# A change to a kernel

A Trainium2 kernel in Tile. Each change is traced through the code before it is run; then its result is given, and at the end why.

## The inputs

From the reference program:

~~~python
D_MODEL = 2048
BATCH = 1
SEQ = 1024
DEPTH = 1
GRID_W = 64
CTX_LEN = 256
D_INNER = D_MODEL
W_A = D_INNER // 2
W_B = D_INNER - W_A
HG_HEADS = 8
HG_DK = W_A // HG_HEADS
HG_DV = W_A // HG_HEADS
ML_HEADS = 4
ML_DH = W_B // ML_HEADS
CHUNK = 64
CONV_K = 3
N_IN = 5 * W_A + 5 * W_B + 4 * ML_HEADS
ALPHA = (2 * DEPTH) ** 0.25
BETA = (8 * DEPTH) ** -0.25
LN_EPS = 1e-5
NORM_EPS = 1e-6
kernel_name = "hymba_hgrn2_mlstm_bidir_dit_block"
_first_inputs = setup_inputs
_narrow_inputs = setup_inputs
~~~

The reference program's inputs, by name, type and shape:

~~~text
x: float32 [1, 1024, 2048]
c: float32 [1, 2048]
ctx: float32 [1, 256, 2048]
c_ctx: float32 [2048]
w_mod: float32 [1, 2048, 6144]
b_mod: float32 [1, 6144]
w_in: float32 [1, 2048, 10256]
conv_w: float32 [1, 3, 3, 2048]
conv_b: float32 [1, 2048]
hg_lb: float32 [2, 2, 1024]
ml_gate_b: float32 [1, 4, 4]
hg_norm_w: float32 [1, 1024]
ml_norm_w: float32 [1, 1024]
w_out: float32 [1, 2048, 2048]
ln_g: float32 [1, 2048]
ln_b: float32 [1, 2048]
~~~

## The kernel

This version passes the check below. Parts that the changes do not touch are left out, as marked.

~~~python
from contextlib import nullcontext
import numpy as np
import concourse.bacc as bacc
import concourse.bass as bass
import concourse.tile as tile
from concourse import mybir
from concourse.bass_utils import run_bass_kernel_spmd
F32 = mybir.dt.float32
F32R = mybir.dt.float32r
U8 = mybir.dt.uint8
AF = mybir.ActivationFunctionType
ALU = mybir.AluOpType
PSUM = bass.MemoryType.PSUM
DRAM = bass.MemoryType.DRAM
D = 2048
NT = 1024
NC = 256
KT = 16
P = 128
# ... lines 20 to 23 left out
CMQ, CMK, CMV, CMO, CMZ, CG = 5120, 6144, 7168, 8192, 9216, 10240
ALPHA = 2.0 ** 0.25
LN_EPS = 1e-5
NORM_EPS = 1e-6
GW = 64
PW = GW + 2
def view(t, off, dims):
    return bass.AP(t.tensor, t.offset + off, [list(t.ap[0])] + [list(d) for d in dims])
class Body:
    def __init__(self, tc, nc, a):
        self.tc, self.nc, self.a = tc, nc, a
# ... lines 35 to 45 stand in the diff
        item = [gen, 0]
        self.sides.append(item)
        return item
    def advance(self, item):
        try:
            item[1] = next(item[0]) or 1
        except StopIteration:
            self.sides.remove(item)
    def tick(self):
        for item in list(self.sides):
            if item not in self.sides:
                continue
            item[1] -= 1
            if item[1] <= 0:
                self.advance(item)
    def finish(self, *items):
        for item in items:
            while item is not None and item in self.sides:
                self.advance(item)
    def run(self):
        tc = self.tc
        with tc.tile_pool(name="const", bufs=1) as self.cp, \
                tc.tile_pool(name="hts", bufs=1) as self.hp, \
# ... lines 69 to 75 stand in the diff
                        self.prelude()
                    with tc.tile_pool(name="ph1", bufs=1) as self.mp:
                        self.phase_ctx()
                with tc.tile_pool(name="ph2", bufs=1) as self.mp:
                    self.phase_mlstm()
                with tc.tile_pool(name="ph3", bufs=1) as self.mp:
                    self.phase_hgrn()
            with tc.tile_pool(name="ph4", bufs=1) as self.mp, \
                    tc.tile_pool(name="pso", bufs=8, space=PSUM) as self.psp:
                self.phase_out()
# ... lines 86 to 92 stand in the diff
        self.nhalf = cp.tile([P, 8], F32, name="nhalf")
        nc.vector.memset(self.nhalf, -0.5)
        self.colv = cp.tile([P, P], F32, name="colv")
        self.cwt = cp.tile([P, 16, 9], F32, name="cwt")
        self.lb = cp.tile([P, 16], F32, name="lb")
        self.oml = cp.tile([P, 16], F32, name="oml")
        self.modc = cp.tile([P, 2, 16, 2], F32, name="modc")
        self.ccol = cp.tile([P, 16], F32, name="ccol")
        self.cols = cp.tile([P, 3, 8, 8], F32, name="gcols")
        self.gbias = cp.tile([64, 2], F32, name="gbias")
# ... lines 103 to 108 left out
        self.m0 = cp.tile([64, 1], F32, name="m0")
        self.ctx_ws = cp.tile([P, 2, 8], F32, name="ctx_ws")
# ... lines 111 to 117 left out
    def vectors(self):
        nc, a, mp = self.nc, self.a, self.mp
# ... lines 120 to 130 left out
        p0 = self.mx()
# ... lines 132 to 137 left out
        p1 = self.mx()
        nc.tensor.transpose(p1[:, 0:P], r1, self.ident)
        nc.vector.tensor_copy(view(self.cwt, 0, [[9, 16]]), self.colv[:, 112:128])
        nc.vector.tensor_copy(view(self.cwt, 1, [[1, 8], [9, 16]]),
                              p1[:, 0:P].rearrange("p (b r) -> p b r", r=16))
        l0 = view(self.colv, 80, [[16, 2], [1, 8]])
        l1 = view(self.colv, 88, [[16, 2], [1, 8]])
        m = mp.tile([P, 2, 8], F32, name="lb_m")
        e0 = mp.tile([P, 2, 8], F32, name="lb_e0")
        e1 = mp.tile([P, 2, 8], F32, name="lb_e1")
        nc.vector.tensor_tensor(out=m, in0=l0, in1=l1, op=ALU.max)
        nc.vector.tensor_tensor(out=e0, in0=l0, in1=m, op=ALU.subtract)
        nc.vector.tensor_tensor(out=e1, in0=l1, in1=m, op=ALU.subtract)
        nc.scalar.activation(out=e0, in_=e0, func=AF.Exp)
        nc.scalar.activation(out=e1, in_=e1, func=AF.Exp)
        nc.vector.tensor_tensor(out=m, in0=e0, in1=e1, op=ALU.add)
        nc.vector.reciprocal(out=m, in_=m)
# ... lines 155 to 161 stand in the diff
            parts = []
            n2 = nk // 2
            if deep:
                free = [f"hh0{i}" for i in range(8)] + [f"hl0{i}" for i in range(8)]
                n = self.wslot
                self.wslot += 1
                raw = self.hp.tile([P, nk, wd], F32, tag=free[n % 4], name=self.nm("wraw"))
                hi = self.hp.tile([P, nk, wd], F32R, tag=free[4 + n % 6], name=self.nm("whi"))
                lo = self.hp.tile([P, nk, wd], F32R, tag=free[10 + n % 6], name=self.nm("wlo"))
                (c0, w), = cols
                nc.sync.dma_start(out=raw, in_=src[k0 * P:(k0 + nk) * P, c0:c0 + w]
                                  .rearrange("(k p) n -> p k n", p=P))
# ... lines 174 to 180 stand in the diff
                                  .rearrange("(k p) n -> p k n", p=P))
                off += w
            for s in range(2):
                hi = self.wp.tile([P, n2, wd], F32R, tag="whi", bufs=3, name=self.nm("whi"))
                lo = self.wp.tile([P, n2, wd], F32R, tag="wlo", bufs=3, name=self.nm("wlo"))
                r = raw[:, s * n2:(s + 1) * n2, :]
                nc.scalar.copy(hi, r)
                nc.vector.tensor_tensor(out=lo, in0=r, in1=hi.bitcast(F32), op=ALU.subtract)
                parts += [(hi[:, i, :], lo[:, i, :]) for i in range(n2)]
        return parts
    def mm3(self, o, hi, lo, xh, xl, start, stop, wst):
        mm = self.nc.tensor.matmul
        if wst:
            mm(o, hi, xh, start=start, stop=False, skip_group_check=True)
            mm(o, hi, xl, start=False, stop=False, skip_group_check=True)
            mm(o, lo, xh, start=False, stop=stop, skip_group_check=True)
        else:
            mm(o, xh, hi, start=start, stop=False, skip_group_check=True)
            mm(o, xh, lo, start=False, stop=False, skip_group_check=True)
            mm(o, xl, hi, start=False, stop=stop, skip_group_check=True)
    def unit_a(self, c0, done, halves=(0, 1)):
        ps = {b: self.pj([P, 512]) for b in halves}
        for kg in range(2):
            parts = self.weights(self.a["w_in"], [(c0, P)], kg * 8, 8)
            for b in halves:
                for kk in range(8):
                    k = kg * 8 + kk
                    self.mm3(ps[b], *parts[kk], *self.xht(k, b), k == 0, k == KT - 1, True)
                    if kk == 3:
                        self.tick()
                if kg == 1:
                    done(b, ps[b])
                self.tick()
    def unit_b(self, cols, done):
        ps = [self.pj([P, 2, 256]) for _ in range(4)]
        for kg in range(4):
            parts = self.weights(self.a["w_in"], cols, kg * 4, 4)
            for b in range(4):
                for kk in range(4):
                    k = kg * 4 + kk
                    xh, xl = self.xht(k, b // 2)
                    for j in range(2):
                        t0 = (b % 2) * 256 + j * P
                        self.mm3(ps[b][:, j, :], *parts[kk], xh[:, t0:t0 + P], xl[:, t0:t0 + P],
                                 k == 0 and j == 0, k == KT - 1, False)
                if kg == 3:
                    done(b, ps[b])
                self.tick()
    def ctx_step(self, ps, kind, c0, kg):
        parts = self.weights(self.a["w_in"], [(c0, 256)], kg * 4, 4)
        for kk in range(4):
            self.ctx_mm(ps, kind, *parts[kk], kg * 4 + kk)
    def ctx_mm(self, ps, kind, hi, lo, k):
        xh, xl = self.cht(k)
        for j in range(2):
            s = slice(j * P, (j + 1) * P)
            first, last = k == 0 and j == 0, k == KT - 1
            if kind == "a":
                self.mm3(ps[:, j, :], hi[:, s], lo[:, s], xh, xl, first, last, True)
            else:
                self.mm3(ps[:, j, :], hi, lo, xh[:, s], xl[:, s], first, last, False)
    def ctx_unit(self, kind, c0, done):
        ps = self.pj([P, 2, 256])
        for kg in range(4):
            self.ctx_step(ps, kind, c0, kg)
            if kg == 3:
                done(ps)
            self.tick()
    def cht(self, k):
        return self.cth[k // 2][:, k % 2, :], self.ctl[k // 2][:, k % 2, :]
    def xht(self, k, b):
        return self.hth[b][k // 2][:, k % 2, :], self.htl[b][k // 2][:, k % 2, :]
    def alloc_ht(self, b):
        self.hth[b] = [self.hp.tile([P, 2, 512], F32R, tag=f"hh{b}{k}", name=self.nm("hh")) for k in range(8)]
        self.htl[b] = [self.hp.tile([P, 2, 512], F32R, tag=f"hl{b}{k}", name=self.nm("hl")) for k in range(8)]
    def prelude(self):
        nc, a, mp = self.nc, self.a, self.mp
        cr = mp.tile([32, P], F32, name="c_rows")
        cs = mp.tile([32, P], F32, name="c_sig")
        with self.tc.high_priority():
            nc.scalar.dma_start(out=cr[0:16], in_=a["c"].rearrange("o (r p) -> (o r) p", p=P))
            nc.scalar.dma_start(out=cr[16:32], in_=a["c_ctx"].rearrange("(r p) -> r p", p=P))
            nc.scalar.dma_start(out=self.ident, in_=a["k_ident"])
            nc.scalar.activation(out=cs, in_=cr, func=AF.Sigmoid)
# ... lines 265 to 285 stand in the diff
        self.alloc_ht(1)
        self.cth = [t[:, :, 256:512] for t in self.hth[1]]
        self.ctl = [t[:, :, 256:512] for t in self.htl[1]]
        xa = []
        for i in range(2):
            xt = [self.hp.tile([P, 1024], F32, tag=f"hh0{i * 2 + s}", name=self.nm("cx")) for s in range(2)]
            for s in range(2):
                nc.scalar.dma_start(out=xt[s], in_=a["ctx"][i * P:(i + 1) * P, s * 1024:(s + 1) * 1024])
            self.ln_norm(xt)
            xa.append(xt)
# ... lines 296 to 340 stand in the diff
        pc = self.mx()
        for j in range(4):
            nc.tensor.matmul(pc[:, j * 2:j * 2 + 2], rows[:, j * P:(j + 1) * P], self.comb,
                             start=True, stop=True)
        dst = self.modc[:, :, 2 * e:2 * e + 2, :]
        nc.vector.tensor_tensor(out=dst, in0=pc[:, 0:8].rearrange("p (c j s) -> p c j s", j=2, s=2),
                                in1=view(self.colv1, 2 * e, [[16, 2], [1, 2], [0, 2]]), op=ALU.add)
    def gate_gen(self):
        nc, a, mp = self.nc, self.a, self.mp
        for u in range(8):
            acc = mp.tile([P, 256], F32, tag="m_bc", bufs=3, name=self.nm("gate_acc"))
            c0 = 2 * D + u * 256
            for kg in range(4):
                with self.tc.high_priority():
                    raw = self.wp.tile([P, 4, 256], F32, tag="wraw", bufs=2, name=self.nm("wraw"))
                    nc.sync.dma_start(out=raw, in_=a["w_mod"][kg * 512:(kg + 1) * 512, c0:c0 + 256]
                                      .rearrange("(k p) n -> p k n", p=P))
                    for kk in range(4):
                        col = self.ccol[:, kg * 4 + kk:kg * 4 + kk + 1]
                        if kg == 0 and kk == 0:
                            nc.vector.tensor_scalar(out=acc, in0=raw[:, kk, :], scalar1=col, scalar2=None,
                                                    op0=ALU.mult)
                        else:
                            nc.vector.scalar_tensor_tensor(out=acc, in0=raw[:, kk, :], scalar=col, in1=acc,
                                                           op0=ALU.mult, op1=ALU.add)
                yield 8
            row = mp.tile([1, 256], F32, tag="m_bc", bufs=3, name=self.nm("gate_row"))
            nc.gpsimd.dma_start(out=row, in_=a["b_mod"][:, c0:c0 + 256])
            pg = self.mx()
# ... lines 370 to 372 left out
    def ln_norm(self, xt):
        nc, mp = self.nc, self.mp
# ... lines 375 to 383 left out
        for t in xt:
            nc.vector.tensor_scalar(out=t, in0=t, scalar1=mv[:, 0:1], scalar2=rs, op0=ALU.subtract, op1=ALU.mult)
    def ln_kp(self, xa, kp, which, hi, lo):
        nc, mp = self.nc, self.mp
        pt = self.mx()
        per = 16 // len(xa[0])
        for kk in range(2):
# ... lines 391 to 394 left out
        raw = mp.tile([P, 2, 256], F32, tag="h_raw", bufs=2, name=self.nm("h_raw"))
        for kk in range(2):
            k = kp * 2 + kk
            sc, sh = self.modc[:, 1, k, which:which + 1], self.modc[:, 0, k, which:which + 1]
            src = pt[:, kk * 256:(kk + 1) * 256]
            if kk == 0:
                nc.vector.tensor_scalar(out=raw[:, kk, :], in0=src, scalar1=sc, scalar2=sh,
                                        op0=ALU.mult, op1=ALU.add)
            else:
                nc.scalar.activation(out=raw[:, kk, :], in_=src, func=AF.Identity, scale=sc, bias=sh)
        nc.scalar.copy(hi, raw)
        (nc.vector if which or kp % 2 else nc.gpsimd).tensor_tensor(out=lo, in0=raw, in1=hi.bitcast(F32), op=ALU.subtract)
    def lat_load(self, i, xa):
        nc, mp = self.nc, self.mp
        for j in range(2):
            xt = mp.tile([P, D], F32, tag="xt", bufs=2, name=self.nm("xt"))
# ... lines 411 to 413 left out
            xa.append([xt])
            yield
    def lat_gen(self, i, xa):
        b, o = i // 2, (i % 2) * 256
        for kp in range(8):
            self.ln_kp(xa, kp, 0, self.hth[b][kp][:, :, o:o + 256], self.htl[b][kp][:, :, o:o + 256])
            yield
    def gates_gen(self, banks, T, ctx):
        nc, mp = self.nc, self.mp
# ... lines 423 to 434 left out
        for bi, ps in enumerate(banks):
            gs = mp.tile([32, 512], F32, tag="g_sb" if ctx else "m_t1", bufs=1 if ctx else 2, name=self.nm("g_sb"))
            nc.scalar.copy(gs[:, :step], ps[0:32, :step])
            for i, dst in ((0, li), (1, lf)):
                pg = self.mx()
# ... lines 440 to 442 left out
                rev = view(dst[32:64], T - 1 - bi * step, [[-1, step]])
                nc.scalar.activation(out=rev, in_=pg[32:64, :step], func=AF.Identity,
                                     bias=self.gbias[32:64, i:i + 1])
            yield
# ... lines 447 to 449 left out
        V.scalar_tensor_tensor(out=t1, in0=t2, scalar=1.0, in1=t1, op0=ALU.subtract, op1=ALU.subtract)
        nc.scalar.activation(out=t2, in_=t2, func=AF.Ln)
        yield
        V.tensor_tensor(out=t2, in0=t2, in1=t1, op=ALU.subtract)
        V.scalar_tensor_tensor(out=lf, in0=lf, scalar=0.0, in1=t2, op0=ALU.min, op1=ALU.subtract)
        nc.gpsimd.memset(t1, 1.0)
        if nch > 1:
            nc.gpsimd.memset(view(t1, 0, [[CH, nch]]), 0.0)
        V.tensor_tensor_scan(out=b, data0=t1, data1=lf, initial=0.0, op0=ALU.mult, op1=ALU.add)
        yield
        V.tensor_tensor_scan(out=m, data0=lf, data1=li, initial=0.0 if ctx else self.m0,
                             op0=ALU.add, op1=ALU.max)
        V.tensor_tensor(out=li, in0=li, in1=b, op=ALU.subtract)
        V.tensor_tensor(out=b, in0=b, in1=m, op=ALU.subtract)
        yield
# ... lines 465 to 471 left out
        V.tensor_tensor(out=w, in0=a3, in1=view(nml, 0, [[1, nch], [0, CH]]), op=ALU.add)
        V.tensor_scalar(out=t1, in0=t1, scalar1=0.0, scalar2=None, op0=ALU.min)
        def natural(dst, src, func, scale=1.0):
            nc.scalar.activation(out=dst[0:32], in_=src[0:32], func=func, scale=scale)
            nc.scalar.activation(out=view(dst[32:64], T - 1, [[-1, T]]), in_=src[32:64], func=func, scale=scale)
        natural(t2, t1, AF.Exp)
        if ctx:
            V.tensor_copy(self.m0, m[:, T - 1:T])
            yield
            pg = self.mx()
            for j in range(2):
                nc.tensor.transpose(pg[:, j * 64:(j + 1) * 64], t2[:, j * P:(j + 1) * P], self.ident[0:64, 0:64])
            V.tensor_copy(view(self.ctx_ws, 0, [[8, 2], [4, 2], [1, 4]]),
                          view(pg, 0, [[64, 2], [32, 2], [1, 4]]))
            return
        yield
# ... lines 488 to 501 left out
        yield
        V.tensor_tensor(out=n3, in0=n3, in1=view(mpv, 0, [[1, nch], [0, CH]]), op=ALU.add)
# ... lines 504 to 506 left out
        for qi, src in enumerate((an, t2, en)):
            yield
            pg = self.mx()
            for c in range(nch):
                nc.tensor.transpose(pg[:, c * 64:(c + 1) * 64], src[:, c * P:(c + 1) * P],
                                    self.ident[0:64, 0:64])
            V.tensor_copy(view(self.cols, qi * 64, [[8, nch], [4, 2], [1, 4]]),
                          view(pg, 0, [[64, nch], [32, 2], [1, 4]]))
    def gates_mm(self, b):
        ps = self.pj([P, 512])
        for k in range(KT):
            xh, xl = self.xht(k, b)
            self.nc.tensor.matmul(ps[0:32, :], self.wg[:, k, :], xh, start=(k == 0), stop=False)
            self.nc.tensor.matmul(ps[0:32, :], self.wg[:, k, :], xl, start=False, stop=(k == KT - 1))
            if k % 6 == 5:
# ... lines 522 to 529 stand in the diff
            def f(ps):
                ks[h] = self.side(self.ctx_k(h, ps))
# ... lines 532 to 551 stand in the diff
            if h == 2:
                self.finish(*lat)
                lat = [self.side(self.chain([], self.lat_load(1, xa[1]), self.lat_gen(1, xa[1]),
                                            self.lat_load(2, xa[2]), self.lat_gen(2, xa[2]),
                                            self.lat_load(3, xa[3])))]
            self.ctx_unit("a", CFF + h * P, lambda ps, h=h: fs.append(self.side(self.ctx_f(h, 0, ps))))
            self.ctx_unit("a", CFB + h * P, lambda ps, h=h: fs.append(self.side(self.ctx_f(h, 1, ps))))
            def i_done(ps, h=h):
                self.finish(*fs)
                fs.clear()
                fs.append(self.side(self.ctx_i(h, ps)))
            self.ctx_unit("b", CI + h * P, i_done)
        self.finish(*lat)
        lat = self.side(self.lat_gen(3, xa[3]))
        gb0 = self.gates_mm(0)
        self.finish(*fs)
        self.early = {}
        for c0 in (CMQ, CMQ + P, CMK):
            self.unit_a(c0, lambda b, ps, c0=c0: self.early.__setitem__(c0, ps), (0,))
        self.finish(lat)
        self.gbanks = [gb0, self.gates_mm(1)]
    def ctx_k(self, h, ps):
        nc, mp = self.nc, self.mp
        V = nc.vector
        kk = mp.tile([P, 2, NC], F32, tag="c_k", name=self.nm("c_k"))
        for j in range(2):
            ch = 8 + h * 2 + j
            pad = mp.tile([P, NC + 2], F32, tag="c_pad", bufs=2, name=self.nm("c_pad"))
            V.memset(pad[:, 0:1], 0.0)
            V.memset(pad[:, NC + 1:NC + 2], 0.0)
            nc.scalar.copy(pad[:, 1:NC + 1], ps[:, j, :])
            acc = mp.tile([P, NC], F32, tag="c_acc", name=self.nm("c_acc"))
            V.tensor_scalar(out=acc, in0=pad[:, 0:NC], scalar1=self.cwt[:, ch, 3:4],
                            scalar2=self.colv[:, 48 + ch:49 + ch], op0=ALU.mult, op1=ALU.add)
            for tap in (1, 2):
                V.scalar_tensor_tensor(out=acc, in0=pad[:, tap:tap + NC], scalar=self.cwt[:, ch, 3 + tap:4 + tap],
                                       in1=acc, op0=ALU.mult, op1=ALU.add)
            sg = mp.tile([P, NC], F32, tag="c_sg", name=self.nm("c_sg"))
            nc.scalar.activation(out=sg, in_=acc, func=AF.Sigmoid)
            V.scalar_tensor_tensor(out=kk[:, j, :], in0=acc, scalar=1.0 / 16.0, in1=sg,
                                   op0=ALU.mult, op1=ALU.mult)
            yield
        yield
        kt = mp.tile([P, 2, 256], F32, tag="c_kt", bufs=2, name=self.nm("c_kt"))
        self.c_kt = getattr(self, "c_kt", {})
        self.c_kt[h] = kt
        pt = self.mx()
        for c in range(2):
            for j in range(2):
                nc.tensor.transpose(pt[:, (c * 2 + j) * P:(c * 2 + j + 1) * P],
                                    kk[:, j, c * P:(c + 1) * P], self.ident)
        nc.scalar.copy(kt, pt.rearrange("p (c n) -> p c n", n=256))
    def ctx_v(self, h, psv):
        nc, mp = self.nc, self.mp
        kt = self.c_kt[h]
        for d in range(2):
            vw = mp.tile([P, 2, 257], F32, tag="c_vw", bufs=2, name=self.nm("c_vw"))
            for c in range(2):
                col = self.ctx_ws[:, c, d * 4 + h:d * 4 + h + 1]
                nc.vector.tensor_scalar(out=vw[:, c, 0:256], in0=psv[:, c, :], scalar1=col,
                                        scalar2=None, op0=ALU.mult)
                nc.vector.tensor_copy(vw[:, c, 256:257], col)
            yield
            for j in range(2):
                pu = self.mx()
                for c in range(2):
                    nc.tensor.matmul(pu[:, 0:257], kt[:, c, j * P:(j + 1) * P], vw[:, c, :],
                                     start=(c == 0), stop=(c == 1))
                st = mp.tile([P, 257], F32, tag="c_st", bufs=2, name=self.nm("c_st"))
                nc.scalar.copy(st, pu[:, 0:257])
                nc.gpsimd.dma_start(out=self.d_ms[h, d, j], in_=st)
                yield
    def ctx_f(self, h, d, ps):
        nc, mp = self.nc, self.mp
        V = nc.vector
        for j in range(2):
            hc = d * 8 + h + j
            f = mp.tile([P, NC], F32, tag="c_f", bufs=2, name=self.nm("c_f"))
# ... lines 630 to 632 left out
            pr = mp.tile([P, NC + 1], F32, tag="c_pr", name=self.nm("c_pr"))
            one = 0 if d == 1 else NC
            V.memset(pr[:, one:one + 1], 1.0)
            if d == 1:
                V.tensor_tensor_scan(out=pr[:, 1:NC + 1], data0=f, data1=f, initial=1.0,
                                     op0=ALU.mult, op1=ALU.min)
                ex = pr[:, 0:NC]
            else:
                rf = view(f, NC - 1, [[-1, NC]])
                V.tensor_tensor_scan(out=view(pr, NC - 1, [[-1, NC]]), data0=rf, data1=rf,
                                     initial=1.0, op0=ALU.mult, op1=ALU.min)
                ex = pr[:, 1:NC + 1]
            kd = mp.tile([P, NC], F32, tag="c_kd", bufs=2, name=self.nm("c_kd"))
            V.tensor_scalar(out=kd, in0=f, scalar1=-1.0, scalar2=1.0, op0=ALU.mult, op1=ALU.add)
            V.tensor_tensor(out=kd, in0=kd, in1=ex, op=ALU.mult)
            yield
            pt = self.mx()
# ... lines 650 to 652 left out
            nc.scalar.copy(kt, pt[:, 0:256].rearrange("p (c n) -> p c n", n=P))
            self.kds[h + j, d] = kt
    def ctx_i(self, h, psv):
        nc, mp = self.nc, self.mp
        v = mp.tile([P, 2, 256], F32, tag="c_v", name=self.nm("c_v"))
        nc.scalar.copy(v, psv)
        yield
        for j in range(2):
            pu = self.mx()
# ... lines 662 to 666 left out
            nc.scalar.copy(st, pu[:, 0:256].rearrange("p (d n) -> p d n", n=P))
            nc.gpsimd.dma_start(out=self.d_hs[h + j].rearrange("d p n -> p d n"), in_=st)
            yield
    def phase_mlstm(self):
        nc, mp = self.nc, self.mp
# ... lines 672 to 674 left out
        for h in range(MH):
            self.mlstm_head(h)
            if h == 0:
                self.gside = self.side(self.gate_gen())
        self.finish(self.tail)
        self.finish(self.gside)
    def mlstm_head(self, h):
        nc, mp = self.nc, self.mp
# ... lines 683 to 688 left out
        def qk(which, j):
            pads = {}
            def done(b, ps):
                if not pads:
                    self.finish(*convs)
                    if which == 0 and j == 0:
                        self.finish(self.tail)
# ... lines 696 to 699 left out
                    nc.gpsimd.memset(view(pad, PW, [[PW, 16], [PW - 1, 2]]), 0.0)
                pad = pads[0]
                nc.scalar.copy(pad[:, 1 + b * 8:9 + b * 8, 1:65], ps.rearrange("p (r w) -> p r w", w=GW))
                pads[b + 1] = True
                if len(pads) == 3:
                    convs[:] = [self.side(self.conv_gen(which, h * 2 + j, j, pad, alloc(which)))]
            return done
        c0 = (CMQ + h * 256, CMK + h * 256)
        if h == 0:
            gg = self.side(self.gates_gen(self.gbanks, NT, False))
        for which in range(2):
# ... lines 711 to 720 left out
            if h == 0 and which == 0:
                self.finish(gg)
        self.finish(*convs[:0])
        sg = self.side(self.chain(convs, self.scores_gen(st)))
        v1 = mp.tile([P, 8, 257], F32, tag="m_v", name=self.nm("m_v"))
        nc.gpsimd.memset(v1[:, :, 256:257], 1.0)
        self.unit_b([(CMV + h * 256, 256)],
                    lambda b, ps: nc.scalar.copy(v1[:, b * 2:b * 2 + 2, 0:256], ps))
        self.finish(sg)
        hs = mp.tile([P, 8, 256], F32, tag="m_kh", name=self.nm("m_h"))
        sw = self.side(self.sweep_gen(h, st, v1, hs))
# ... lines 732 to 749 left out
        self.finish(sw)
        self.tail = self.side(self.my_gen(h, hs))
    def chain(self, items, *gens):
        for it in list(items):
            while it in self.sides:
                yield
        yield
        for gen in gens:
            yield from gen
    def conv_gen(self, which, ch, j, pad, dst):
        nc, mp = self.nc, self.mp
        V = nc.vector
        ch = which * 8 + ch
        for hb in range(2):
            acc = mp.tile([P, 8, GW], F32, tag="m_t1", bufs=2, name=self.nm("m_acc"))
            for tap in range(9):
                dy, dx = tap // 3, tap % 3
                src = pad[:, hb * 8 + dy:hb * 8 + dy + 8, dx:dx + GW]
                wc = self.cwt[:, ch, tap:tap + 1]
                if tap == 0:
                    V.tensor_scalar(out=acc, in0=src, scalar1=wc, scalar2=self.colv[:, 48 + ch:49 + ch],
                                    op0=ALU.mult, op1=ALU.add)
                else:
                    V.scalar_tensor_tensor(out=acc, in0=src, scalar=wc, in1=acc, op0=ALU.mult, op1=ALU.add)
                if tap in (2, 5):
                    yield
# ... lines 776 to 780 left out
            yield
    def scores_gen(self, st):
        nc, mp = self.nc, self.mp
# ... lines 784 to 787 left out
        for g in range(2):
            pt = self.mx()
            for c in range(4):
                cc = (g * 4 + c) * P
                for j in range(2):
                    nc.tensor.matmul(pt[:, c * P:(c + 1) * P], k[:, j, cc:cc + P], q[:, j, cc:cc + P],
                                     start=(j == 0), stop=(j == 1))
            nc.scalar.copy(sc[:, g * 4:g * 4 + 4, :], pt.rearrange("p (c t) -> p c t", t=P))
            yield
        for c2 in range(4):
            pt = self.mx()
            for c in range(2):
                for j in range(2):
                    cc = (c2 * 2 + c) * P
                    nc.tensor.transpose(pt[:, (c * 2 + j) * P:(c * 2 + j + 1) * P], k[:, j, cc:cc + P],
                                        self.ident)
            nc.scalar.copy(kt[:, c2 * 2:c2 * 2 + 2, :], pt.rearrange("p (c n) -> p c n", n=256))
            yield
    def sweep_gen(self, h, st, v1, hs):
        nc, mp = self.nc, self.mp
# ... lines 808 to 810 left out
        for d in range(2):
            t = mp.tile([P, 2, 257], F32, tag=f"m_cn{d}", name=self.nm("m_cn"))
            nc.gpsimd.dma_start(out=t, in_=self.d_ms[h, d].rearrange("j p n -> p j n"))
            cn.append(t)
            t = mp.tile([P, 8], F32, tag=f"m_dec{d}", name=self.nm("m_dec"))
            nc.gpsimd.dma_start(out=t, in_=self.d_dec[d * 32 + h:d * 32 + h + 1, :].to_broadcast([P, 8]))
            dec.append(t)
        def prep(step, d):
# ... lines 819 to 825 left out
            V.scalar_tensor_tensor(out=w, in0=bc[:, 0, :], scalar=self.cols[:, 0, c, ci:ci + 1],
# ... lines 827 to 883 left out
    def put_y(self, pt, scale, gate, yt, r0, g, tag, n):
        nc, mp = self.nc, self.mp
        nc.vector.scalar_tensor_tensor(out=yt, in0=pt, scalar=scale, in1=gate, op0=ALU.mult, op1=ALU.mult)
        hl = []
        for i in range(2):
            hl.append(mp.tile([P, 512], F32R, tag=tag, bufs=n, name=self.nm("yhl")))
# ... lines 890 to 894 left out
        nc, mp = self.nc, self.mp
# ... lines 896 to 906 left out
        nc, mp = self.nc, self.mp
# ... lines 908 to 915 left out
    def hgrn_head(self, h):
        nc, mp = self.nc, self.mp
        V = nc.vector
        T = NT
# ... lines 920 to 924 left out
                st["kk"] = mp.tile([P, 2, T], F32, tag="h_kk", name=self.nm("h_kk"))
# ... lines 926 to 937 left out
                V.tensor_scalar(out=st["kk"][:, d, s], in0=fv, scalar1=-1.0, scalar2=1.0,
                                op0=ALU.mult, op1=ALU.add)
# ... lines 940 to 952 left out
        def z_done(b, ps):
            if not zt:
                self.finish(*turns)
                zt.append(mp.tile([P, T], F32, tag="h_z", name=self.nm("h_z")))
# ... lines 957 to 961 left out
        self.tail = self.side(self.hout_gen(h, st, v, zt[0]))
    def v_gen(self, v, vt, b):
        yield
        pt = self.mx()
        for c in range(4):
            cc = b * 4 + c
            self.nc.tensor.transpose(pt[:, c * P:(c + 1) * P], vt[:, cc * P:(cc + 1) * P], self.ident)
        self.nc.scalar.copy(v[:, b * 4:b * 4 + 4, :], pt.rearrange("p (c t) -> p c t", t=P))
    def levels_gen(self, st):
        nc, mp = self.nc, self.mp
        V = nc.vector
        T = NT
        qq, kk, ff = st["qq"], st["kk"], st["ff"]
        sc = mp.tile([P, T], F32, tag="h_sc", name=self.nm("h_sc"))
        st["sc"] = sc
        def kmix(lv, g):
            B = 1 << lv
            km = mp.tile([P, 512], F32, tag="h_t2", bufs=3, name=self.nm("h_km"))
            nc.scalar.copy(view(km, 0, [[2 * B, 512 // (2 * B)], [B, 2], [1, B]]),
                           view(kk, g * 512, [[2 * B, 512 // (2 * B)], [T + B, 2], [1, B]]))
# ... lines 982 to 985 left out
        def tiles(kms, rhs, n):
            pt = self.mx()
            p3 = pt[:, 0:8 * n].rearrange("p (c t) -> p c t", t=n)
            for c in range(8):
                cc = (c % 4) * P
                for j in range(NQ):
                    q0 = j * TW
                    nc.tensor.matmul(p3[q0:q0 + TW, c, :], kms[c // 4][:, cc + q0:cc + q0 + TW], rhs(c * P, j),
                                     start=True, stop=True, skip_group_check=True)
            return p3
        kss = []
        for g in range(2):
            s = slice(g * 512, (g + 1) * 512)
            ks = mp.tile([P, 512], F32, tag="h_t1", bufs=2, name=self.nm("h_ks"))
            V.tensor_tensor(out=ks, in0=kk[:, 0, s], in1=kk[:, 1, s], op=ALU.add)
            kss.append(ks)
        yield
        p3 = tiles(kss, lambda o, j: qq[:, 0, o + j * TW:o + (j + 1) * TW], TW)
        nc.scalar.copy(scd, p3)
# ... lines 1005 to 1009 left out
        yield
        for lv in range(7):
# ... lines 1012 to 1014 left out
            if 2 * B <= TW:
                p3 = tiles(kms, lambda o, j: view(qq, o + j * TW, [[2 * B, TW // (2 * B)], [T + B, 2], [1, B]]), TW)
            else:
                def other(o, j):
                    t = (j * TW // B ^ 1) * B
                    return view(qq, o + t + (T if t & B else 0), [[1, B]])
                p3 = tiles(kms, other, B)
            for g in range(2):
                o = g * 512
                fk = view(ff, o + T + B, [[2 * B, np_], [-(T + B), 2], [0, B]])
                kv = view(kk, o, dimg)
# ... lines 1026 to 1028 left out
                fq = view(ff, o + B, [[2 * B, np_], [T - B, 2], [0, B]])
                qv = view(qq, o, dimg)
                V.tensor_tensor(out=qv, in0=qv, in1=fq, op=ALU.mult)
                fe = view(ff, o, [[T, 2], [2 * B, np_]])
                fo = view(ff, o + B, [[T, 2], [2 * B, np_]])
                V.tensor_tensor(out=fe, in0=fe, in1=fo, op=ALU.mult)
            if 2 * B <= TW:
                V.copy_predicated(out=scd, mask=view(self.lvl, lv * TW, [[0, 8], [1, TW]]), data=p3)
            else:
                for q0 in range(0, P, B):
                    t = q0 ^ B
                    nc.scalar.copy(s3[q0:q0 + B, :, t:t + B], p3[q0:q0 + B])
            if 2 * B == TW:
                for q0 in range(0, P, TW):
                    nc.scalar.copy(s3[q0:q0 + TW, :, q0:q0 + TW], scd[q0:q0 + TW])
            yield 2
        for d, g in ((0, 0), (1, 1), (0, 1), (1, 0)):
            pt = self.mx()
            for c in range(4):
                cc = (g * 4 + c) * P
                nc.tensor.transpose(pt[:, c * P:(c + 1) * P], kk[:, d, cc:cc + P], self.ident)
            nc.scalar.copy(kk[:, d, g * 512:(g + 1) * 512], pt)
            if (d, g) == (1, 1):
                yield
    def hout_gen(self, h, st, v, zt):
        nc, mp = self.nc, self.mp
        V = nc.vector
        T = NT
        qq, kk, ff, sc = st["qq"], st["kk"], st["ff"], st["sc"]
        S = []
        for d in range(2):
            sa = mp.tile([P, 8, P], F32, tag=f"h_S{d}", name=self.nm("h_S"))
            nc.gpsimd.dma_start(out=sa[:, 0 if d == 0 else 7, :], in_=self.d_hs[h, d])
            S.append(sa)
        yield
        for d, g in ((0, 0), (1, 1), (0, 1), (1, 0)):
            pu = self.mx()
            for c in range(4):
                cc = (g * 4 + c) * P
                nc.tensor.matmul(pu[:, c * P:(c + 1) * P], kk[:, d, cc:cc + P], v[:, g * 4 + c, :],
                                 start=True, stop=True)
            for i in range(4):
# ... lines 1071 to 1074 left out
                V.scalar_tensor_tensor(out=S[d][:, nx, :], in0=S[d][:, c, :],
                                       scalar=view(ff, (1 - d) * T + c * P, [[1, 1]]),
                                       in1=pu[:, (c % 4) * P:(c % 4 + 1) * P], op0=ALU.mult, op1=ALU.add)
            if d == 1:
                yield
        pos = []
        for g in range(2):
            po = self.mx()
            for c in range(4):
                cc = g * 4 + c
                o = po[:, c * P:(c + 1) * P]
                nc.tensor.matmul(o, sc[:, cc * P:(cc + 1) * P], v[:, cc, :], start=True, stop=False)
                nc.tensor.matmul(o, qq[:, 1, cc * P:(cc + 1) * P], S[0][:, cc, :], start=False, stop=False)
                nc.tensor.matmul(o, qq[:, 0, cc * P:(cc + 1) * P], S[1][:, cc, :], start=False, stop=True)
            pos.append(po)
        ys = []
        for g in range(2):
# ... lines 1092 to 1099 left out
            V.tensor_tensor(out=y, in0=po.rearrange("p (c t) -> p c t", t=P), in1=view(ss, 0, [[1, 4], [0, P]]),
                            op=ALU.mult)
            ys.append(y)
        yield 2
        for g in range(2):
            pt = self.mx()
# ... lines 1106 to 1109 left out
            yield
    def phase_out(self):
        nc, a, mp = self.nc, self.a, self.mp
        self.yh = [[None] * 8 for _ in range(2)]
        self.yl = [[None] * 8 for _ in range(2)]
        self.order = [4, 5, 6, 7, 0, 1, 2, 3]
        for b in range(2):
            for i, kp in enumerate(self.order):
                hi = self.hp.tile([P, 2, 512], F32R, tag=f"hh{b}{i}", name=self.nm("yh"))
                lo = self.hp.tile([P, 2, 512], F32R, tag=f"hl{b}{i}", name=self.nm("yl"))
                for p, t in ((0, hi), (1, lo)):
                    nc.gpsimd.dma_start(out=t, in_=self.d_y[p, kp * 256:(kp + 1) * 256, b * 512:(b + 1) * 512]
                                      .rearrange("(k p) t -> p k t", p=P))
                self.yh[b][kp], self.yl[b][kp] = hi, lo
        for t0, n in ((0, 4), (4, 2), (6, 2)):
            self.out_group(t0, n, t0 == 6)
    def out_group(self, t0, n, last):
        nc, a, mp = self.nc, self.a, self.mp
        V = nc.vector
        wd, nu = 512, D // 512
        res = [mp.tile([P, D], F32, tag="res", bufs=4, name=self.nm("res")) for _ in range(n)]
        for i in range(n):
            nc.scalar.dma_start(out=res[i], in_=a["x"][(t0 + i) * P:(t0 + i + 1) * P, :])
        st = [mp.tile([P, nu, 6], F32, tag="o_st", bufs=4, name=self.nm("o_st")) for _ in range(n)]
# ... lines 1134 to 1138 left out
        for u in range(nu):
            c0 = u * wd
            gb = mp.tile([P, wd], F32, tag="o_gb", bufs=2, name=self.nm("o_gb"))
            nc.gpsimd.dma_start(out=gb, in_=self.d_gate[:, c0:c0 + wd].to_broadcast([P, wd]))
            def evac(i, p, u=u, c0=c0, gb=gb):
                rv = res[i][:, c0:c0 + wd]
                t = mp.tile([P, wd], F32, tag="o_t", bufs=2, name=self.nm("o_t"))
# ... lines 1146 to 1150 left out
            self.out_unit(t0, n, c0, wd, evac, last and u == nu - 1)
        if not last:
            self.out_norm(t0, n, last, res, st, nu, range(n))
    def out_norm(self, t0, n, last, res, st, nu, tiles):
        nc, a, mp = self.nc, self.a, self.mp
# ... lines 1156 to 1164 left out
        for q in range(4):
# ... lines 1166 to 1173 left out
            for i in tiles:
# ... lines 1175 to 1182 left out
                else:
                    V.scalar_tensor_tensor(out=rv, in0=rv, scalar=mv[:, 0:1], in1=lg,
                                           op0=ALU.subtract, op1=ALU.mult)
# ... lines 1186 to 1191 left out
    def out_unit(self, t0, n, c0, wd, done, stagger):
        banks = [self.pj([P, wd]) for _ in range(n)]
        ks_all = [k for kp in self.order for k in (2 * kp, 2 * kp + 1)]
        ng = KT // 2
        parts = {}
# ... lines 1197 to 1199 left out
        for kg, b in steps:
            ks = ks_all[kg * 2:kg * 2 + 2]
            if kg not in parts:
                parts[kg] = self.weights(self.a["w_out"], [(c0, wd)], ks[0], 2, t0 >= 4)
            t = (t0 + b) * P
            for kk, k in enumerate(ks):
                yh = self.yh[t // 512][k // 2][:, k % 2, t % 512:t % 512 + P]
                yl = self.yl[t // 512][k // 2][:, k % 2, t % 512:t % 512 + P]
                self.mm3(banks[b], *parts[kg][kk], yh, yl, k == ks_all[0], k == ks_all[-1], False)
            if kg == ng - 1:
                done(b, banks[b])
def constants():
    ident = np.eye(P, dtype=np.float32)
    s = np.arange(P)[:, None]
    t = np.arange(P)[None, :]
    s0, t0 = s % 32, t[:, 0:32]
# ... lines 1216 to 1224 stand in the diff
            for r in range(4):
                sel[(i * 2 + d) * 4 + r, i, d * 32 + r] = 1.0
                sel[16 + (i * 2 + d) * 4 + r, i, d * 32 + r] = 1.0
    return {"k_ident": ident, "k_lvl": lvl, "k_mbias": mb, "k_comb": comb, "k_sel": sel}
def body(tc, nc, **a):
    Body(tc, nc, a).run()
_CONST = constants()
_SHAPES = {"x": (NT, D), "c": (1, D), "ctx": (NC, D), "c_ctx": (D,), "w_mod": (D, 3 * D), "b_mod": (1, 3 * D),
           "w_in": (D, N_IN), "conv_w": (1, 3, 3, D), "conv_b": (1, D), "hg_lb": (2, 2, 1024),
           "ml_gate_b": (1, 4, 4), "hg_norm_w": (1, 1024), "ml_norm_w": (1, 1024), "w_out": (D, D),
           "ln_g": (1, D), "ln_b": (1, D)}
def kernel(**inputs):
    arrays = {n: np.ascontiguousarray(np.asarray(inputs[n]).reshape(s)) for n, s in _SHAPES.items()}
# ... lines 1238 to 1251 left out
    return np.asarray(r.results[0]["out_0_dram"]).reshape(1, NT, D)
~~~

## The check

Each version is built for the chip and then run in the instruction-level simulator with its race detector on. The run must end, and the outputs must be finite and agree with the reference within bounds. A version can fail by a data race, a semaphore race, a deadlock, NaN or inf, wrong values, a read of memory that it has not written, or a refusal by the build. The simulator fills memory that was never written with NaN and refuses most reads of bytes that still belong to an earlier tile. Tile gives a tile its slot at its first write; tiles of one tag take their slots in the order in which the code first writes them, while other ready work may be reordered; a deadlock over slots is found when the kernel is built. The race detector takes semaphore waits and drains, with what follows from them, as order. Queue order serves between TensorE's matmuls and transposes, except in the row-tile case below; on another engine it does not order a compute instruction's write after an earlier compute instruction's read, whatever the distance. It also counts as data races, when nothing orders them, two engines on one PSUM bank and 32-partition quadrant, reads included; two matmuls from different row tiles of one tiling mode into one bank and quadrant; and two Pool instructions in which different Q7 cores both read or both write the same 16 partitions, the cores being counted from each operand's start partition. A wait on an engine's compute instruction covers its earlier compute instructions. Most reads of SBUF or PSUM bytes last written under another tensor's name are refused, padding included.

## Change 1, to the kernel above

~~~diff
--- before.py
+++ after.py
@@ -35,11 +35,15 @@
         self.n = 0
         self.sides = []
         self.wslot = 0
+        self.nmx = 0
+        self.mx3 = False
     def nm(self, s):
         self.n += 1
         return f"{s}_{self.n}"
     def mx(self):
-        return self.psm.tile([P, 512], F32, tag="mx", name=self.nm("mx"))
+        self.nmx += 1
+        tag, bufs = ("mx3", 1) if self.mx3 and self.nmx % 3 == 0 else ("mx", 2)
+        return self.psm.tile([P, 512], F32, tag=tag, bufs=bufs, name=self.nm("mx"))
     def pj(self, shape):
         return self.psp.tile(shape, F32, tag="pj", name=self.nm("pj"))
     def side(self, gen):
@@ -69,7 +73,7 @@
                 tc.tile_pool(name="wts", bufs=1) as self.wp, \
                 tc.tile_pool(name="dr", bufs=1, space=DRAM) as self.dp:
             with tc.tile_pool(name="psp", bufs=5, space=PSUM) as self.psp, \
-                    tc.tile_pool(name="psm", bufs=3, space=PSUM) as self.psm:
+                    tc.tile_pool(name="psm", bufs=2, space=PSUM) as self.psm:
                 self.setup()
                 with tc.tile_pool(name="wgp", bufs=1) as self.gp:
                     with tc.tile_pool(name="ph1a", bufs=1) as self.mp:
@@ -86,7 +90,7 @@
     def setup(self):
         nc, a, cp, dp = self.nc, self.a, self.cp, self.dp
         self.ident = cp.tile([P, P], F32, name="ident")
-        self.comb = cp.tile([4, 2], F32, name="comb")
+        self.comb = cp.tile([P, 2], F32, name="comb")
         nc.gpsimd.dma_start(out=self.comb, in_=a["k_comb"])
         self.ones = cp.tile([P, 1], F32, name="ones")
         nc.vector.memset(self.ones, 1.0)
@@ -155,7 +159,7 @@
         nc.vector.tensor_tensor(out=view(self.lb, 0, [[8, 2], [1, 8]]), in0=e0, in1=m, op=ALU.mult)
         nc.vector.tensor_scalar(out=self.oml, in0=self.lb, scalar1=-1.0, scalar2=1.0,
                                 op0=ALU.mult, op1=ALU.add)
-    def weights(self, src, cols, k0, nk, deep=False, ahead=True):
+    def weights(self, src, cols, k0, nk, deep=False, ahead=True, pool=None):
         nc = self.nc
         wd = sum(w for _, w in cols)
         with self.tc.high_priority() if ahead else nullcontext():
@@ -174,7 +178,10 @@
                 nc.scalar.copy(hi, raw)
                 nc.vector.tensor_tensor(out=lo, in0=raw, in1=hi.bitcast(F32), op=ALU.subtract)
                 return [(hi[:, i, :], lo[:, i, :]) for i in range(nk)]
-            raw = self.wp.tile([P, nk, wd], F32, tag="wraw", bufs=2, name=self.nm("wraw"))
+            if pool is None:
+                raw = self.wp.tile([P, nk, wd], F32, tag="wraw", bufs=2, name=self.nm("wraw"))
+            else:
+                raw = pool.tile([P, nk, wd], F32, tag="praw", bufs=6, name=self.nm("wraw"))
             off = 0
             for c0, w in cols:
                 nc.sync.dma_start(out=raw[:, :, off:off + w], in_=src[k0 * P:(k0 + nk) * P, c0:c0 + w]
@@ -265,21 +272,18 @@
             nc.vector.tensor_tensor(out=cs, in0=cs, in1=cr, op=ALU.mult)
             pc = self.mx()
             nc.tensor.transpose(pc[:, 0:32], cs, self.ident[0:32, 0:32])
-            cc = mp.tile([P, 2, 16], F32, name="c_cols")
-            nc.vector.tensor_copy(cc, pc[:, 0:32].rearrange("p (b r) -> p b r", r=16))
-            ch = mp.tile([P, 16, 4], F32R, name="c_parts")
-            nc.scalar.copy(view(ch, 0, [[2, 2], [4, 16]]), cc)
-            nc.vector.tensor_tensor(out=view(ch, 1, [[2, 2], [4, 16]]), in0=cc,
-                                    in1=view(ch, 0, [[2, 2], [4, 16]]).bitcast(F32), op=ALU.subtract)
-        nc.vector.tensor_copy(self.ccol, cc[:, 0, :])
+            ch = mp.tile([P, 16, 32], F32, name="c_pad32")
+            nc.gpsimd.memset(ch, 0.0)
+            nc.vector.tensor_copy(view(ch, 0, [[1, 2], [32, 16]]), pc[:, 0:32].rearrange("p (b r) -> p b r", r=16))
+        nc.vector.tensor_copy(self.ccol, pc[:, 0:16])
         self.wg = self.gp.tile([P, 16, 32], F32R, name="wg")
         gr = mp.tile([P, 16, 16], F32, name="wg_raw")
         nc.scalar.dma_start(out=gr, in_=a["w_in"][:, CG:CG + 16].rearrange("(k p) n -> p k n", p=P))
         hi, lo = self.wg[:, :, 0:16], self.wg[:, :, 16:32]
         nc.scalar.copy(hi, gr)
         nc.vector.tensor_tensor(out=lo, in0=gr, in1=hi.bitcast(F32), op=ALU.subtract)
-        units = [self.pj([P, 2, 256]) for _ in range(4)]
-        gp = self.pj([P, 512])
+        units = [self.pj([P, 2, 256]) for _ in range(5)]
+        units.append(self.psm.tile([P, 2, 256], F32, tag="mx3", bufs=1, name=self.nm("mx")))
         rows = self.adaln_cols(0, ch)
         self.vectors()
         self.hth, self.htl = [None, None], [None, None]
@@ -296,45 +300,38 @@
         for e in range(9):
             if 0 < e < 8:
                 rows = self.adaln_cols(e, ch)
-            for h in range(2 if e else 0):
+            for h in range(3 if e else 0):
                 k0 = 2 * e - 2
-                parts = self.weights(a["w_in"], [(CMK + h * 256, 256), (CMV + h * 256, 256)], k0, 2, ahead=False)
+                parts = self.weights(a["w_in"], [(CMK + h * 256, 256), (CMV + h * 256, 256)], k0, 2, ahead=False,
+                                     pool=mp)
                 for kk in range(2):
                     hi, lo = parts[kk]
                     for i, kind in enumerate("ab"):
                         s = slice(i * 256, (i + 1) * 256)
                         self.ctx_mm(units[h * 2 + i], kind, hi[:, s], lo[:, s], k0 + kk)
-            for k in (2 * e - 2, 2 * e - 1) if e else ():
-                xh, xl = self.cht(k)
-                nc.tensor.matmul(gp[0:32, 0:256], self.wg[:, k, :], xh, start=(k == 0), stop=False)
-                nc.tensor.matmul(gp[0:32, 0:256], self.wg[:, k, :], xl, start=False, stop=(k == KT - 1))
             if e < 8:
                 self.adaln_mod(e, rows)
                 self.ln_kp(xa, e, 1, self.cth[e], self.ctl[e])
         self.first = units
-        self.first_g = gp
     def adaln_cols(self, e, ch):
         nc, a, mp = self.nc, self.a, self.mp
         ps = self.mx()
         for kp in range(8):
-            raw = self.hp.tile([P, 2, 512], F32, tag=f"hl0{self.wslot % 8}", name=self.nm("am_raw"))
+            tag = (["hl0%d" % i for i in range(8)] + ["hh0%d" % i for i in range(4, 8)])[self.wslot % 12]
             self.wslot += 1
+            raw = self.hp.tile([P, 2, 512], F32, tag=tag, name=self.nm("am_raw"))
             for sec in range(2):
                 c0 = sec * D + e * 256
                 nc.sync.dma_start(out=raw[:, :, sec * 256:(sec + 1) * 256],
                                   in_=a["w_mod"][kp * 256:(kp + 1) * 256, c0:c0 + 256]
                                   .rearrange("(k p) n -> p k n", p=P))
-            hi = mp.tile([P, 2, 512], F32R, tag="am_hi", bufs=5, name=self.nm("am_hi"))
-            lo = mp.tile([P, 2, 512], F32R, tag="am_lo", bufs=5, name=self.nm("am_lo"))
-            nc.scalar.copy(hi, raw)
-            eng = nc.vector
-            eng.tensor_tensor(out=lo, in0=raw, in1=hi.bitcast(F32), op=ALU.subtract)
             for kk in range(2):
                 k = kp * 2 + kk
-                nc.tensor.matmul(ps[0:4, :], ch[:, k, :], hi[:, kk, :], start=(k == 0), stop=False)
-                nc.tensor.matmul(ps[0:4, :], ch[:, k, :], lo[:, kk, :], start=False, stop=(k == KT - 1))
-        rows = mp.tile([4, 512], F32, tag="mod_rows", bufs=2, name=self.nm("mod_rows"))
-        nc.vector.tensor_copy(rows, ps[0:4, :])
+                o = 32 * (k % 4)
+                nc.tensor.matmul(ps[o:o + 32, :], ch[:, k, :], raw[:, kk, :], start=(k < 4), stop=(k >= KT - 4),
+                                 skip_group_check=True)
+        rows = mp.tile([P, 512], F32, tag="mod_rows", bufs=2, name=self.nm("mod_rows"))
+        nc.vector.tensor_copy(rows, ps)
         return rows
     def adaln_mod(self, e, rows):
         nc = self.nc
@@ -522,8 +519,15 @@
                 self.tick()
         return ps
     def phase_ctx(self):
+        nc = self.nc
         self.alloc_ht(0)
-        g = self.side(self.gates_gen([self.first_g], NC, True))
+        self.mx3 = True
+        gp = self.mx()
+        for k in range(KT):
+            xh, xl = self.cht(k)
+            nc.tensor.matmul(gp[0:32, 0:256], self.wg[:, k, :], xh, start=(k == 0), stop=False)
+            nc.tensor.matmul(gp[0:32, 0:256], self.wg[:, k, :], xl, start=False, stop=(k == KT - 1))
+        g = self.side(self.gates_gen([gp], NC, True))
         ks, vs = {}, {}
         prev = {}
         def k_done(h):
@@ -532,20 +536,16 @@
             return f
         def v_done(h):
             def f(ps):
-                self.finish(g, ks[h], prev.get(h))
-                prev[h + 1] = self.side(self.ctx_v(h, ps))
+                prev[h + 1] = self.side(self.chain([i for i in (g, ks[h], prev.get(h)) if i], self.ctx_v(h, ps)))
             return f
-        k_done(0)(self.first[0])
-        self.tick()
-        k_done(1)(self.first[2])
-        self.tick()
-        v_done(0)(self.first[1])
-        v_done(1)(self.first[3])
+        for h in range(3):
+            k_done(h)(self.first[h * 2])
+            v_done(h)(self.first[h * 2 + 1])
+            self.tick()
         xa = [[] for _ in range(4)]
         lat = [self.side(self.chain([], self.lat_load(0, xa[0]), self.lat_gen(0, xa[0])))]
-        for h in (2, 3):
-            self.ctx_unit("a", CMK + h * 256, k_done(h))
-            self.ctx_unit("b", CMV + h * 256, v_done(h))
+        self.ctx_unit("a", CMK + 3 * 256, k_done(3))
+        self.ctx_unit("b", CMV + 3 * 256, v_done(3))
         self.kds = {}
         fs = []
         for h in range(0, HH, 2):
@@ -1216,9 +1216,9 @@
     lvl = np.stack([((s0 // (2 * B) == t0 // (2 * B)) & (s0 // B != t0 // B)) for B in (1, 2, 4, 8, 16)],
                    axis=1).astype(np.float32)
     mb = np.stack([np.where(s <= t, 0.0, -1e30), np.where(s >= t, 0.0, -1e30)], axis=1).astype(np.float32)
-    comb = np.zeros((4, 2), np.float32)
-    comb[0:2, 0] = 1.0
-    comb[2:4, 1] = 1.0
+    comb = np.zeros((P, 2), np.float32)
+    comb[0::32, 0] = 1.0
+    comb[1::32, 1] = 1.0
     sel = np.zeros((32, 2, 64), np.float32)
     for i in range(2):
         for d in range(2):
~~~

### Trace

Step 1. The hunks in order.
- `mx()`: counter `nmx`, flag `mx3`. With the flag on, each third call takes tag "mx3" (1 bank), the others "mx" (2 banks).
- `psm` default bufs goes from 3 to 2; `psp` stays at 5.
- `comb` becomes [128, 2].
- `weights` takes `pool`; with it, raw has tag "praw", bufs 6.
- `prelude`: `c_cols` and `c_parts` give way to `c_pad32` [128,16,32] F32; `ccol` is read from `pc`; `units` is five "pj" tiles plus one "mx3" tile; `gp` is removed here.
- The e loop handles three heads.
- `adaln_cols`: raw over 12 tags, fp32 matmuls into four 32-partition column groups, `rows` [128,512].
- `phase_ctx`: `mx3 = True`, `gp = self.mx()`, 32 gate matmuls, `v_done` through `chain`, heads 0 to 2 from `self.first`, head 3 by `ctx_unit`.
- `constants`: `comb` ones at rows 0::32 and 1::32.

Step 2. PSUM space. "pj" 5 + "mx" 2 + "mx3" 1 = 8 banks of 2 KiB, exactly the eight. [P,2,256] F32 is 2 KiB, one bank. It fits.

Step 3. SBUF in `ph1a`. "am_hi" and "am_lo" took 2 x 5 x 4096 = 40960 bytes; "praw" takes 6 x 4096 = 24576, and `c_pad32` 2048. The pool shrinks.

Step 4. Are all bytes of `ch` and `ps` written? `nc.gpsimd.memset(ch, 0.0)` covers 512 columns, then `view(ch, 0, [[1, 2], [32, 16]])` puts (b, r) at 32r + b: c in column 0, c_ctx in column 1. For k = 0..3, o = 0, 32, 64, 96 with start=True, so each quadrant is opened by its own first matmul; k = 4 returns to o = 0 without start; k = 12..15 stop. The Trainium skill's PSUM page gives the zero region as bank x written quadrants, so the four groups do not clear one another. All contract over 128 partitions, so there is one row tile, and column tiles on disjoint partitions may share a bank. `tensor_copy(rows, ps)` reads 128 written partitions.

Step 5. Does the combination still sum correctly? `comb[0::32, 0]` picks rows 0, 32, 64, 96, the four partial sums for c; `comb[1::32, 1]` those for c_ctx. The other rows hold zeros, so they add nothing. The full fp32 product replaces the hi/lo split; values agree. The DRAM declaration of `k_comb` is in left-out lines.

Step 6. The raw tags: hl00..hl07 and hh04..hh07. The `cx` tiles use hh00..hh03 (`i * 2 + s`). No tag is shared between them, so no long-lived `xa` tile blocks an `am_raw` tile.

Step 7. Is prelude safe with two "mx" slots? pc, ps, p0, p1, then for each e the ps, pc and pt tiles are each written and evacuated by vector or scalar copies without needing a later "mx" tile. The third bank is held by `units[5]` from e = 1 on. Nothing stalls in the printed lines.

Step 8. Who frees `units[5]`? It is `self.first[5]`, handed to `v_done(2)`, and read only in `ctx_v`: `tensor_scalar(out=vw[:, c, 0:256], in0=psv[:, c, :], scalar1=col`. `col` is a slice of `self.ctx_ws`. That is written at the end of `gates_gen` with ctx True: `V.tensor_copy(view(self.ctx_ws, ...), view(pg, ...))`. So the "mx3" bank is released only after the context gates are finished.

Step 9. Does `gates_gen` need the "mx3" bank first? By the printed calls: pc 1, ps 2, p0 3, p1 4, e = 0 gives 5 and 6, e = 1..7 gives three each, 27. `gp` is call 28, tag "mx". `side` only appends, so g does not run until `self.tick()` after head 0. In that tick g stands first. `for i, dst in ((0, li), (1, lf)): pg = self.mx()` makes call 29, tag "mx", and call 30. 30 % 3 == 0, so this `pg` takes tag "mx3".

Step 10. Could hidden calls move the count away from this? `gp`, and then the two `pg` of the banks loop, are three consecutive calls if lines 423 to 434 and 440 to 442 hold none, since no other side has run between them. One of any three consecutive numbers is a multiple of 3. So whatever the starting count, one of the three is "mx3". `gp` is the source of `gs`, the first `pg` fills li, the second fills lf, and all feed `t2`, transposed into `ctx_ws`. Each residue leads to the same place.

Step 11. The cycle with call 30: the first write of `pg` waits for the single "mx3" slot; the slot waits for the release of `units[5]`; the release waits for all its accessors, the reads in `ctx_v(2)` included; these need `ctx_ws`; `ctx_ws` needs lf; lf needs `pg`. Can reordering break it? No: each link is a data dependency or a slot with bufs=1, and priority does not alter them. `chain` also places the reads after g in the code.

Step 12. Do other places fail earlier? `v_done` dropping `finish` leaves the ordering to `chain`, which waits for g, ks[h] and prev to leave `sides`, so `self.c_kt[h]` exists when `ctx_v` starts. The moved gate matmuls read `cht(k)`, written in prelude under the `hh1`/`hl1` tiles, and `self.wg`, still live in `gp` pool. New operands: memset on gpsimd goes to SBUF, PSUM reads are on vector. No illegality appears.

Step 13. Weighing. The adaln rewrite, the constants and the space all close. The slot cycle on "mx3" between `units[5]` and the gates' `pg` tile is certain on every schedule and would be met when the kernel is built, before any simulation. The forecast is a deadlock over slots.

Verdict before the run: it deadlocks (chance of passing: 4 in 100).

### Result

The version deadlocked.

~~~text
DeadlockException: Deadlock detected!
Tile mx_286_1589 (needed by I-1590, InstMatmult from kernel.py::437) is waiting for a slot of tag 'mx3' of pool 'psm' (bufs=1); all of that tag's slots are held by mx_7_130.
Tile xt_518_2766 (needed by I-2767, InstDMACopy from kernel.py::409) is waiting for a slot of tag 'xt' of pool 'ph1' (bufs=2); all of that tag's slots are held by xt_324_1764, xt_336_1822.
Tile c_kt_334_1815 (needed by I-1821, InstTensorCopy from kernel.py::603) is waiting for a slot of tag 'c_kt' of pool 'ph1' (bufs=2); all of that tag's slots are held by c_kt_311_1698, c_kt_322_1757.
Tile c_pr_475_2538 (needed by I-2539, InstMemset from kernel.py::635) is waiting for a slot of tag 'c_pr' of pool 'ph1' (bufs=1); all of that tag's slots are held by c_pr_464_2489.
Tile c_kd_465_2492 (needed by I-2493, InstTensorScalarPtr from kernel.py::646) is waiting for a slot of tag 'c_kd' of pool 'ph1' (bufs=2); all of that tag's slots are held by c_kd_427_2304, c_kd_440_2359.
Tile c_f_540_2876 (needed by I-2877, InstActivation from kernel.py::630) is waiting for a slot of tag 'c_f' of pool 'ph1' (bufs=2); all of that tag's slots are held by c_f_463_2486, c_f_474_2535.
Tile pj_588_3112 (needed by I-3123, InstMatmult from kernel.py::205) is waiting for a slot of tag 'pj' of pool 'psp' (bufs=5); all of that tag's slots are held by pj_352_1896, pj_3_126, pj_500_2670, pj_543_2885, pj_5_128.
Tile whi_606_3183 (needed by I-3185, InstTensorCopy from kernel.py::194) is waiting for a slot of tag 'whi' of pool 'wts' (bufs=3); all of that tag's slots are held by whi_590_3115, whi_592_3119, whi_604_3179.
Tile wraw_621_3276 (needed by I-3277, InstDMACopy from kernel.py::187) is waiting for a slot of tag 'wraw' of pool 'wts' (bufs=2); all of that tag's slots are held by wraw_603_3177, wraw_614_3232.
If the tiles on a line above must be live at the same time, raise bufs= for their tag or give some of them another tag.
  line 1247, in kernel: with tile.TileContext(nc) as tc:
~~~

## Trying a fix

Steps 8 to 11 found it: mx_286_1589 waits for tag 'mx3' (bufs=1), held by mx_7_130, `units[5]`. "mx3" must start after `ctx_v(2)` last reads it. The waiting c_kt_334_1815 shows a second slip: three heads write two "c_kt" slots early; `ctx_k(h)` must follow `ctx_v(h - 2)`.

~~~diff
--- before.py
+++ after.py
@@ -522,5 +522,4 @@
         nc = self.nc
         self.alloc_ht(0)
-        self.mx3 = True
         gp = self.mx()
         for k in range(KT):
@@ -533,5 +532,5 @@
         def k_done(h):
             def f(ps):
-                ks[h] = self.side(self.ctx_k(h, ps))
+                ks[h] = self.side(self.chain([prev.get(h - 1)], self.ctx_k(h, ps)))
             return f
         def v_done(h):
@@ -612,4 +611,6 @@
                                         scalar2=None, op0=ALU.mult)
                 nc.vector.tensor_copy(vw[:, c, 256:257], col)
+            if (h, d) == (2, 1):
+                self.mx3 = True
             yield
             for j in range(2):
~~~

Every "mx3" tile now follows the last read of `units[5]` in the code. Without the chain, the `pt` tiles of heads 2 and 3 could fill both "mx" banks while waiting for "c_kt"; the chain removes that and adds no bytes. Held "pj" tiles stay within five by the printed ticks. The remaining risk is in left-out lines, chiefly a sweep tile kept while the fixed rotation returns to its bank. Passing is more likely than not. Chance of passing: 76 in 100.

The patched version passed the check.

The run confirms that the two edits together pass; the patched version was not run on a chip. The patch cures the fault. It gives up "mx3" until `ctx_v(2)` has made its last read. "Every "mx3" tile" is wrong: `units[5]` is one, and only later ones follow. c_kt_334_1815 "shows" a wait, not a proven second slip; the `chain` edit was not run alone. The "pj" count assumed no yields in left-out lines.

## Why change 1 failed

The rule comes from Tile: a slot is freed only after all accesses to its tile, so a later tile of a one-slot tag may not feed any access to the holder.

Before the change, the V banks that wait for the gates lay in "pj", and no "mx" slot was held for them. `v_done` also called `self.finish(g, ks[h], prev.get(h))`, so `v_done(1)` finished `ctx_v(0)` before head 2 wrote its "c_kt" tile.

On a chip. The build stops while the instructions are being ordered, so no program exists and nothing reaches a chip.

The trace in hindsight. The forecast of a deadlock over slots was right. Steps 8 to 11 decided it, and they hold. The call numbers in step 9 rest on left-out lines that might call `mx()`; step 10 removes the dependence on the starting count, given no call in the unseen lines of `gates_gen` ahead of its banks loop or inside it. Step 12 went as far as `self.c_kt[h]` existing and did not count slots: three `ctx_k` generators start from `self.first` against `bufs=2`, while `ctx_v(0)` waits for the gates. The patched version orders these tiles by `chain([prev.get(h - 1)], ...)`, which also starts `ctx_k` of heads 0 and 1 one tick later.

To carry over. When a long-lived tile is placed in a one-slot tag that a rotating allocator also uses, list what its accesses need, and check that none of those producers waits for a tile of the same tag that comes after it.
